# A change to a kernel

A Trainium2 kernel in Tile. Each change is traced through the code before it is run; then its result is given, and at the end why.

## The inputs

From the reference program:

~~~python
D_MODEL = 2048
BATCH = 1
SEQ = 256
DEPTH = 1
GRID_W = 64
D_ATTN = D_MODEL // 2
HEAD_DIM = 128
N_ATTN_HEADS = D_ATTN // HEAD_DIM
WIN_R = 8
WIN_C = 16
D_REC = D_MODEL - D_ATTN
REC_BLOCKS = 8
REC_BLOCK_W = D_REC // REC_BLOCKS
CONV_W = 4
C_RG = 8.0
D_IN_PROJ = 3 * D_ATTN + 2 * D_REC
D_FF = -(-8 * D_MODEL // (3 * 256)) * 256
D_PLE = 256
EPS = 1e-6
NEG_INF = -1e9
GLA_HEADS = 4
GLA_DK = 64
GLA_DV = 128
GLA_GATE_RANK = 16
GLA_TAU = 16.0
GLA_CHUNK = 64
DIL_HEADS = 12
DIL_PATTERNS = ((128, 1), (512, 4), (2048, 16))
ROPE_THETA = 500000.0
ROPE_DIM = HEAD_DIM // 4
MASK_VALUE = -1e30
PEER_HEADS = 8
PEER_NKEYS = 128
PEER_NEXPERTS = PEER_NKEYS * PEER_NKEYS
PEER_QDIM = 256
PEER_TOPK = 16
PEER_TOKEN_BLOCK = 128
GLA_QK_W = GLA_HEADS * GLA_DK
GLA_V_W = GLA_HEADS * GLA_DV
DIL_W = DIL_HEADS * HEAD_DIM
MIX_W = GLA_V_W + DIL_W
IN_SPLITS = (GLA_QK_W, GLA_QK_W, GLA_V_W, GLA_GATE_RANK, GLA_GATE_RANK, GLA_V_W, DIL_W, DIL_W, DIL_W)
IN_W = sum(IN_SPLITS)
def setup_inputs(seed=0):
    out = dict(first_inputs(seed))
    for name, value in second_inputs(seed + 1).items():
        if name != "x":
            out[name + "_2"] = value
    return out
def setup_inputs(seed=0):
    import zlib
    import numpy as np
    out = dict(_drawn_inputs(seed))
    spreads = {}
    factors = {'rpb': 4.123,
     'b_rg_a': 8.0,
     'b_rg_i': 8.0,
     'g_attn_out': 3.862,
     'g_rec_out': 3.746,
     'g_mix_post': 2.938,
     'g_ffn_pre': 3.043,
     'g_ffn_post': 3.99,
     'g_ple_pre': 7.586,
     'g_ple_post': 4.067,
     'norm1_g_2': 5.567,
     'gla_up_f_2': 3.262,
     'gla_bias_f_2': 6.991,
     'gla_up_b_2': 3.577,
     'gla_bias_b_2': 7.076,
     'gla_out_g_2': 25.692,
     'q_norm_g_2': 8.0,
     'k_norm_g_2': 8.0,
     'norm2_g_2': 33.68}
    for name, (base, spread) in spreads.items():
        noise = np.random.default_rng([zlib.crc32(name.encode()), seed]).standard_normal(out[name].shape)
        drawn = base * np.exp(spread * noise) if base else spread * noise
        out[name] = jnp.asarray(drawn.astype(out[name].dtype))
    for name, factor in factors.items():
        out[name] = (out[name] * factor).astype(out[name].dtype)
    return out
~~~

## The kernel

This version passes the check below. Parts that the changes do not touch are left out, as marked.

~~~python
from collections import deque
from contextlib import ExitStack
import concourse.bass as bass
import concourse.tile as tile
from concourse import mybir
from concourse._compat import with_exitstack
F32 = mybir.dt.float32
F32R = mybir.dt.float32r
BF16 = mybir.dt.bfloat16
U32 = mybir.dt.uint32
I32 = mybir.dt.int32
AF = mybir.ActivationFunctionType
ALU = mybir.AluOpType
AX = mybir.AxisListType
PSUM = bass.MemoryType.PSUM
DRAM = bass.MemoryType.DRAM
P = 128
S = 256
D = 2048
NK = D // P
EPS = 1e-6
DFF = 5632
NF = DFF // 512
BIG = 3.0e38
HSCALE = 128.0 ** -0.5
AHEAD = 20
NSLOT = 28
NEV = 7
LOOK = 3
MANUAL = ()
TCKW = {}
WIDE = 2
SKEW = 3
SC0 = 1.7
PB = 1.6
RES = 12
NFILL = 2
GP = 3
DP = 3
V_CW, V_CB, V_BA, V_BI, V_LAM = 0, 32, 40, 56, 72
V_GREC, V_GATT = 88, 96
V_GPRE, V_GFFN, V_GPLE, V_N1, V_N2 = 104, 120, 136, 152, 168
NV = 184
class Prog:
    def __init__(self):
        self.items = []
        self._pre = None
    def pre(self, fn):
        self._pre = fn
    def w(self, src, fn, cols=1024, pool_lo=False):
        self.items.append(("w", src, fn, cols, pool_lo, self._pre))
        self._pre = None
    def wm(self, srcs, fn):
        self.items.append(("wm", srcs, fn))
    def do(self, fn):
        self.items.append(("do", fn))
    def budget(self, b):
        self.items.append(("budget", b))
    def side(self, fn, alone=True):
        self.items.append(("side", fn, alone))
    def join(self):
        self.items.append(("join",))
@with_exitstack
def block_kernel(ctx, tc, a, out, stop=None):
    nc = tc.nc
    te, ve, sc, gp = nc.tensor, nc.vector, nc.scalar, nc.gpsimd
    const = ctx.enter_context(tc.tile_pool(name="const", bufs=1))
    wp = ctx.enter_context(tc.tile_pool(name="wp", bufs=4))
    act = ctx.enter_context(tc.tile_pool(name="act", bufs=NSLOT))
    ev = ctx.enter_context(tc.tile_pool(name="ev", bufs=NEV))
    sm = ctx.enter_context(tc.tile_pool(name="sm", bufs=2))
    ps = ctx.enter_context(tc.tile_pool(name="ps", bufs=4, space=PSUM))
    dr = ctx.enter_context(tc.tile_pool(name="dr", bufs=1, space=DRAM))
    cnt = [0]
    def nm(s):
        cnt[0] += 1
        return f"{s}_{cnt[0]}"
    def slot(shape, s, dt=F32):
        return act.tile(shape, dt, tag="s4", name=nm(s))
    def e2(shape, s, dt=F32):
        return ev.tile(shape, dt, tag="e2", name=nm(s))
    def small(shape, s, dt=F32, bufs=None):
        return sm.tile(shape, dt, tag=s, name=nm(s), bufs=bufs or 2)
    def junk():
        return ev.tile([P, 512], BF16, tag="junk", name=nm("junk"), bufs=2)
    def p_mm(s="mm"):
        return ps.tile([P, 512], F32, tag="mm", name=nm(s), bufs=4)
    def p_tp(shape, s="tp"):
        return ps.tile(shape, F32, tag="tp", name=nm(s), bufs=2)
    def p_at(shape, s="at"):
        return ps.tile(shape, F32, tag="at", name=nm(s), bufs=2)
    def f(ap):
        return ap.bitcast(F32)
    ident = const.tile([P, P], F32, name="ident")
    vec = const.tile([P, NV], F32, name="vec")
    iota = const.tile([P, P], F32, name="iota")
    ones2 = const.tile([P, 2], F32, name="ones2")
    mhalf = const.tile([P, 8], F32, name="mhalf")
    h = [const.tile([P, D], F32, name=f"h{m}") for m in range(2)]
    def hc(m, j):
        return h[m][:, j * 512:(j + 1) * 512]
    def rstd(ssq, n, width, name, r=None):
        t = small([P, n], name + "t")
        ve.tensor_reduce(t, ssq, axis=AX.X, op=ALU.add)
        t2 = small([P, n], name + "u")
        ve.tensor_scalar(t2, t, 1.0 / width, EPS, op0=ALU.mult, op1=ALU.add)
        r = small([P, n], name) if r is None else r
        gp.tensor_tensor(r, t2, mhalf[:, :n], op=ALU.pow)
        return r
    def rsqrt(r, x, n):
        g = small([P, n], "rsg", I32, bufs=4)
        y = small([P, n], "rsy", bufs=4)
        ve.tensor_single_scalar(g, x.bitcast(I32), 1, op=ALU.logical_shift_right)
        ve.tensor_scalar(r.bitcast(I32), g, -1.0, 1597463007.0, op0=ALU.mult, op1=ALU.add)
        for _ in range(3):
            ve.tensor_tensor(y, r, r, op=ALU.mult)
            ve.tensor_tensor(y, y, x, op=ALU.mult)
            ve.tensor_scalar(y, y, -0.5, 1.5, op0=ALU.mult, op1=ALU.add)
            ve.tensor_tensor(r, r, y, op=ALU.mult)
    def hilo(hi, lo, src, g=None):
        if g is None:
            sc.activation(hi, src, AF.Copy)
            ve.tensor_tensor(lo, src, f(hi), op=ALU.subtract)
        else:
            sc.activation(hi, src, AF.Copy, scale=g)
            ve.scalar_tensor_tensor(lo, src, g, f(hi), op0=ALU.mult, op1=ALU.subtract)
    def mm3(pt, xh, xl, wh, wl, first, last):
        te.matmul(pt, xh, wh, start=first, stop=False)
        te.matmul(pt, xh, wl, start=False, stop=False)
        te.matmul(pt, xl, wh, start=False, stop=last)
    prog = Prog()
    def gemm(blocks, kps, kall, src, xt, evac, pool_lo=False, state=None, ncol=512):
        state = {} if state is None else state
        for kp in kps:
            for b in blocks:
                def fn(wh, wl, kp=kp, b=b):
                    if kp == kall[0]:
                        state[b] = [p_mm(), p_mm()]
                    for jj in range(2):
                        for m in range(2):
                            xh, xl = xt(2 * kp + jj, m)
                            c = slice(jj * ncol, (jj + 1) * ncol)
                            mm3(state[b][m][:, :ncol], xh, xl, wh[:, c], wl[:, c],
                                kp == kall[0] and jj == 0, kp == kall[1] and jj == 1)
                prog.w(src(b, kp), fn, pool_lo=pool_lo)
                if kp == kall[1] and evac is not None:
                    prog.do(lambda b=b: evac(b, state[b]))
        return state
    emit = {}
    def units_m(b, kps, kall, xt, state, units, m):
        for kp, (wh, wl) in zip(kps, units):
            for jj in range(2):
                xh, xl = xt(2 * kp + jj, m)
                c = slice(jj * 512, (jj + 1) * 512)
                mm3(state[b][m], xh, xl, wh[:, c], wl[:, c],
                    kp == kall[0] and jj == 0, kp == kall[1] and jj == 1)
    def gemm_tail(b, kps, kall, src, xt, evac_m, bound=None):
        kps = list(kps)
        state = gemm([b], kps[:-SKEW], kall, src, xt, None)
        kps = kps[-SKEW:]
        def fn(units):
            for m in range(2):
                units_m(b, kps, kall, xt, state, units, m)
                if m == 1 and bound is not None:
                    bound.update(0, [0])
                evac_m(b, m, state[b][m])
                if bound is not None:
                    bound.rstd(m)
            if bound is not None:
                emit["fetch"](1)
                bound.update(0, [1])
                emit["fetch"](2)
                bound.update(0, [2, 3])
        prog.wm([src(b, kp) for kp in kps], fn)
    def gemm_head(b, kps, kall, src, xt, evac, bound, then=None):
        kps = list(kps)
        state = {}
        def fn(units):
            state[b] = [p_mm(), p_mm()]
            units_m(b, kps[:SKEW], kall, xt, state, units, 0)
            bound.update(1, range(4))
            while fillers:
                fillers.pop(0)()
            units_m(b, kps[:SKEW], kall, xt, state, units, 1)
            bound.stats()
        prog.wm([src(b, kp) for kp in kps[:SKEW]], fn)
        if then is not None:
            then()
        return gemm([b], kps[SKEW:], kall, src, xt, evac, state=state)
    fillers = []
    class Bound:
        def __init__(self, name, parts, nxt, xt, gcol, late=None):
            self.name, self.parts, self.nxt, self.xt, self.gcol = name, parts, nxt, xt, gcol
            self.late, self.r = late, {}
        def rstd(self, m):
            self.r[m] = rstd(st["post" + self.name][:, m:m + 1], 1, D, "p%d" % m + self.name)
        def update(self, m, js):
            for j in js:
                if j == 1 and self.late is not None:
                    self.late(m)
                ve.scalar_tensor_tensor(hc(m, j), self.parts[j][:, m], self.r[m], hc(m, j),
                                        op0=ALU.mult, op1=ALU.add)
                norm_T_m(self.xt, j, self.gcol, m)
        def stats(self):
            for m in range(2):
                stats(self.nxt, ms=[m])
                first_r(self.nxt, m)
    def both(evac_m):
        def e(b, pts):
            for m in range(2):
                evac_m(b, m, pts[m])
        return e
    class XT:
        def __init__(self, n):
            self.h, self.l, self.n = {}, {}, n
        def alloc(self, j):
            self.h[j] = slot([P, 4, S], "xh", F32R)
            self.l[j] = slot([P, 4, S], "xl", F32R)
            return self.h[j], self.l[j]
        def __call__(self, kt, m):
            j, i = divmod(kt, 4)
            c = slice(m * P, (m + 1) * P)
            return self.h[j][:, i, c], self.l[j][:, i, c]
    def norm_T(xt, j, gcol):
        xh, xl = xt.alloc(j)
        for q in range(2):
            pt = p_tp([P, 2, S])
            for i in range(2):
                kt = 4 * j + 2 * q + i
                for m in range(2):
                    te.transpose(pt[:, i, m * P:(m + 1) * P], h[m][:, kt * P:(kt + 1) * P], ident)
            for i in range(2):
                kt = 4 * j + 2 * q + i
                hilo(xh[:, 2 * q + i], xl[:, 2 * q + i], pt[:, i], vec[:, gcol + kt:gcol + kt + 1])
    def norm_T_m(xt, j, gcol, m):
        if m == 0:
            xt.alloc(j)
        xh, xl = xt.h[j], xt.l[j]
        c = slice(m * P, (m + 1) * P)
        pt = p_tp([P, 4, P])
        for i in range(4):
            te.transpose(pt[:, i], h[m][:, (4 * j + i) * P:(4 * j + i + 1) * P], ident)
        for i in range(4):
            kt = 4 * j + i
            hilo(xh[:, i, c], xl[:, i, c], pt[:, i], vec[:, gcol + kt:gcol + kt + 1])
    def block_T(xt, j, tok):
        xh, xl = xt.alloc(j)
        for q in range(2):
            pt = p_tp([P, 2, S])
            for i in range(2):
                for m in range(2):
                    te.transpose(pt[:, i, m * P:(m + 1) * P],
                                 tok[m][:, (2 * q + i) * P:(2 * q + i + 1) * P], ident)
            hilo(xh[:, 2 * q:2 * q + 2], xl[:, 2 * q:2 * q + 2], pt)
    def evac_scaled(dst, pts, r):
        sc.activation(dst[:, 0], pts[0], AF.Copy, scale=r[:, 0:1])
        return ve.tensor_scalar(dst[:, 1], pts[1], r[:, 1:2], None, op0=ALU.mult)
    def to_channels(tok, cols=4):
        pts = []
        for q in range(cols // 2):
            pt = p_tp([P, 2, S])
            for i in range(2):
                for m in range(2):
                    te.transpose(pt[:, i, m * P:(m + 1) * P],
                                 tok[:, m, (2 * q + i) * P:(2 * q + i + 1) * P], ident)
            pts.append(pt)
        return pts
    st = {}
    xt1 = XT(NK)
    def load0():
        nc.scalar.dma_start(vec, a["vec"])
        ve.memset(ones2, 1.0)
        ve.memset(mhalf, -0.5)
    def load_x():
        with tc.issue_after(st["dma"].ins):
            nc.sync.dma_start(ident, a["ident"])
            nc.sync.dma_start(iota, a["iota"])
            for m in range(2):
                nc.sync.dma_start(h[m], a["x"][m])
    def prep0(kp):
        j, o = divmod(2 * kp, 4)
        if o == 0:
            st["xT", j] = slot([P, 4, S], "xT0")
            xt1.alloc(j)
        t = st["xT", j]
        nc.sync.dma_start(t[:, o:o + 2], a["xT"][:, j, o:o + 2])
        for i in (o, o + 1):
            kt = 4 * j + i
            hilo(xt1.h[j][:, i], xt1.l[j][:, i], t[:, i], vec[:, V_GPRE + kt:V_GPRE + kt + 1])
    def stats(name, js=range(4), ms=range(2)):
        if name not in st:
            st[name] = small([P, 2, 4], "ss" + name, bufs=1)
        for j in js:
            for m in ms:
                sc.activation(junk(), hc(m, j), AF.Square, accum_out=st[name][:, m, j:j + 1])
    def first_r(name, m=None):
        if "r" + name not in st:
            st["r" + name] = small([P, 2], "r" + name, bufs=1)
        for m in (range(2) if m is None else [m]):
            rstd(st[name][:, m:m + 1], 1, D, "q" + name, st["r" + name][:, m:m + 1])
    load0()
    def make_s8():
        lam = vec[:, V_LAM:V_LAM + 16]
        ab, e, w, w2, po, t = (small([P, 16], "lam%d" % i, bufs=1) for i in range(6))
        ve.tensor_scalar(t, lam, -1.0, None, op0=ALU.mult)
        ve.tensor_tensor(ab, lam, t, op=ALU.min)
        sc.activation(e, ab, AF.Exp)
        ve.tensor_scalar(w, e, 2.0, None, op0=ALU.add)
        ve.reciprocal(w2, w)
        ve.tensor_tensor(w, e, w2, op=ALU.mult)
        ve.tensor_tensor(w2, w, w, op=ALU.mult)
        ve.memset(po, 1.0 / 19.0)
        for k in (17, 15, 13, 11, 9, 7, 5, 3, 1):
            ve.tensor_tensor(po, po, w2, op=ALU.mult)
            ve.tensor_scalar(po, po, 1.0 / k, None, op0=ALU.add)
        ve.scalar_tensor_tensor(po, po, 2.0, w, op0=ALU.mult, op1=ALU.mult)
        s8 = const.tile([P, 16], F32, name="s8")
        n8 = const.tile([P, 16], F32, name="n8")
        ve.scalar_tensor_tensor(s8, t, 0.0, po, op0=ALU.max, op1=ALU.add)
        ve.tensor_scalar(s8, s8, 8.0, None, op0=ALU.mult)
# ... lines 321 to 323 left out
    def rec_gen(g):
        xr, yg = st["xr", g], st["yg", g]
        if g == 0:
            with tc.issue_after(st["xr_evac"].ins):
                make_s8()
            yield 2.0
        xc = slot([P, 4, S], "xc")
        for q, pt in enumerate(to_channels(xr)):
            for i in range(2):
                n = 4 * g + 2 * q + i
                y = xc[:, 2 * q + i]
                x = pt[:, i]
                def cw(j, n=n):
                    return vec[:, V_CW + j * 8 + n:V_CW + j * 8 + n + 1]
# ... lines 338 to 345 left out
        for z in range(2):
# ... lines 347 to 350 left out
            for i in range(4):
                n = 4 * g + i
                pt = p_at([P, 2, S])
                te.matmul(pt[:, 0], wa[:, i, 0], xc[:, i], start=True, stop=True)
                te.matmul(pt[:, 1], wa[:, i, 1], xc[:, i], start=True, stop=True)
                zc = z * 8 + n
                sc.activation(rg[z][:, i], pt[:, 0], AF.Sigmoid, bias=vec[:, V_BA + zc:V_BA + zc + 1])
                sc.activation(ig[z][:, i], pt[:, 1], AF.Sigmoid, bias=vec[:, V_BI + zc:V_BI + zc + 1])
                yield 0.9
            gp.tensor_tensor(ig[z], ig[z], xc, op=ALU.mult)
        for z in range(2):
            av[z] = slot([P, 4, S], "av")
# ... lines 363 to 374 left out
        for z in range(2):
# ... lines 376 to 378 left out
            for i in range(4):
# ... lines 380 to 383 left out
                yield 0.6
            hs.append(hz)
        gy = slot([P, 4, S], "gy")
        for q, pt in enumerate(to_channels(yg)):
            sc.activation(gy[:, 2 * q:2 * q + 2], pt, AF.Gelu_apprx_tanh)
            yield 0.6
        gp.tensor_tensor(hs[0], hs[0], hs[1], op=ALU.add)
        ve.tensor_tensor(gy, gy, hs[0], op=ALU.mult)
        yield 1.1
# ... lines 393 to 403 left out
    def channel_sums(sqT):
        gp.tensor_tensor(sqT[:, 0:2], sqT[:, 0:2], sqT[:, 2:4], op=ALU.add)
        gp.tensor_tensor(sqT[:, 0], sqT[:, 0], sqT[:, 1], op=ALU.add)
    def token_sums(sqT, name, g):
        if name not in st:
            st[name] = small([P, 2, 2], name, bufs=1)
        pt = p_at([P, 2, 2])
        for m in range(2):
            te.matmul(pt[:, m], sqT[:, 0, m * P:(m + 1) * P], ones2, start=True, stop=True)
        ve.tensor_copy(st[name][:, :, g:g + 1], pt[:, :, 0:1])
    def softmax_rows(E, negm, s_sb, den):
        for m in range(2):
            sc.activation(E[:, m], s_sb[:, m], AF.Exp, bias=negm[:, m:m + 1], accum_out=den[:, m:m + 1])
    def scale_rows(E, den):
        rd = small([P, 2], "rden", bufs=4)
        ve.reciprocal(rd, den)
        for m in range(2):
            ve.tensor_scalar(E[:, m], E[:, m], rd[:, m:m + 1], None, op0=ALU.mult)
    def probs_T(E):
        pt = p_tp([P, 2, S])
        for kb in range(2):
            for m in range(2):
                te.transpose(pt[:, kb, m * P:(m + 1) * P], E[:, m, kb * P:(kb + 1) * P], ident)
        PT = e2([P, 2, S], "PT")
        sc.activation(PT, pt, AF.Copy)
        return PT
    def attend(v, i, PT):
        pt = p_at([P, S])
        for kb in range(2):
            te.matmul(pt, v[:, kb, i * P:(i + 1) * P], PT[:, kb], start=kb == 0, stop=kb == 1)
        return pt
    def attn1_gen(g):
# ... lines 436 to 438 left out
        for dst, srcb in ((qT, q), (kT, k)):
            for qq, pt in enumerate(to_channels(srcb)):
                if qq:
                    sc.activation(dst[:, 2:4], pt, AF.Copy)
                else:
                    ve.tensor_copy(dst[:, 0:2], pt)
                yield 0.6
# ... lines 446 to 448 left out
        def scores(i):
            if i % 2 == 0:
                bias[i // 2] = slot([P, 2, 2, S], "bias")
                nc.scalar.dma_start(bias[i // 2], a["bias"][2 * g + i // 2])
            pt = p_at([P, 2, S])
            for m in range(2):
                te.matmul(pt[:, m], qT[:, i, m * P:(m + 1) * P], kT[:, i], start=True, stop=True)
            s_sb = e2([P, 2, S], "s_sb")
            mx = small([P, 2], "mx", bufs=4)
            for m in range(2):
# ... lines 459 to 466 left out
        def values(i):
            pt = attend(v, i, PT.pop(i))
            n = 4 * g + i
            hilo(xh[:, i], xl[:, i], pt, vec[:, V_GATT + n:V_GATT + n + 1])
            sc.activation(sqT[:, i], pt, AF.Square)
        yield None
        for i in range(6):
# ... lines 474 to 476 left out
            if 1 <= i <= 4:
                PT[i - 1] = probs_T(pr.pop(i - 1))
                yield 0.3
            if i < 4:
                scores(i)
                yield 1.6
            yield None
        channel_sums(sqT)
        yield None
        yield None
        token_sums(sqT, "ssatt", g)
        yield 0.2
    def evac_in1(key):
        def ev1(b, pts):
            t = slot([P, 2, 512], key[0])
            r = st["rn0"]
            if key[0] == "q":
                if "rq" not in st:
                    st["rq"] = small([P, 2], "rq", bufs=1)
                    ve.tensor_scalar(st["rq"], r, HSCALE, None, op0=ALU.mult)
                r = st["rq"]
            st[key[0] + "_evac"] = evac_scaled(t, pts, r)
            st[key] = t
        return ev1
    order = [("yg", 0), ("xr", 0), ("yg", 1), ("xr", 1)]
    for g in range(2):
        order += [("q", g), ("k", g), ("v", g)]
    for b, key in enumerate(order):
        if b == 0:
            s0 = {}
            for kp in range(8):
                prog.pre(lambda kp=kp: prep0(kp))
                if kp == 6:
                    prog.do(load_x)
                if kp == 7:
                    prog.do(lambda: (stats("n0"), first_r("n0")))
                gemm([b], [kp], (0, 7), lambda b, kp: a["w_in"][b, kp], xt1, evac_in1(key), state=s0)
        else:
            gemm([b], range(8), (0, 7), lambda b, kp: a["w_in"][b, kp], xt1, evac_in1(key))
        if key[0] == "xr":
            prog.side(lambda g=key[1]: rec_gen(g))
        if key[0] == "v":
            prog.side(lambda g=key[1]: attn1_gen(g))
    prog.budget(1.4)
    gb = {}
    def load_gb(name):
        t = [slot([P, 2, 512], "gb") for _ in range(2)]
        for i in range(2):
            nc.scalar.dma_start(t[i], a["gb_" + name][i])
        gb[name] = t
    mix = {}
    prog.do(lambda: load_gb("mix"))
    def evac_rec(b, pts):
        if "rrec" not in st:
            st["rrec"] = rstd(st["ssrec"], 2, 1024, "rrec")
        mix[b] = slot([P, 2, 512], "mix")
        evac_scaled(mix[b], pts, st["rrec"])
    def post_sq(name, b, m, t):
        key = "post" + name
        if key not in st:
            st[key] = small([P, 2, 4], key, bufs=1)
        sc.activation(junk(), t, AF.Square, accum_out=st[key][:, m, b:b + 1])
    def times_g(name, b, dst, src, eng=None):
        (eng or ve).tensor_tensor(dst, src, gb[name][b // 2][:, b % 2], op=ALU.mult)
    def evac_att(b, m, pt):
        if "ratt" not in st:
            st["ratt"] = rstd(st["ssatt"], 2, 1024, "ratt")
        t = mix[b][:, m]
        ve.scalar_tensor_tensor(t, pt, st["ratt"][:, m:m + 1], t, op0=ALU.mult, op1=ALU.add)
        post_sq("mix", b, m, t)
        if b < 3:
            times_g("mix", b, t, t)
    gemm_w = lambda name: (lambda b, kp: a[name][b, kp])
    for b in range(4):
        if b == 0:
            prog.do(lambda: None)
        gemm([b], range(0, 4), (0, 3), gemm_w("w_out"), xtm, evac_rec)
    prog.join()
    xtf = XT(NK)
    pT = XT(2)
    ple = {}
    pdram = dr.tile([4, P, 2, 512], F32, name="pdram")
    def load_p():
        t = slot([P, 2, S], "pT")
        nc.scalar.dma_start(t, a["pT"])
        pT.h[0] = slot([P, 2, S], "ph", F32R)
        pT.l[0] = slot([P, 2, S], "pl", F32R)
        hilo(pT.h[0], pT.l[0], t)
    def proj(blocks, away=False):
        for n, b in enumerate(blocks):
            def fn(wh, wl, b=b, n=n):
                pts = [p_mm(), p_mm()] if n % 2 else [p_at([P, 512]), p_at([P, 512])]
                for jj in range(2):
                    for m in range(2):
                        xh, xl = pT(jj, m)
                        c = slice(jj * 512, (jj + 1) * 512)
                        mm3(pts[m], xh, xl, wh[:, c], wl[:, c], jj == 0, jj == 1)
                def evac():
                    t = slot([P, 2, 512], "ple")
                    for m in range(2):
                        sc.activation(t[:, m], pts[m], AF.Copy)
                    if away:
                        nc.scalar.dma_start(pdram[b], t)
                    else:
                        ple[b] = t
                fillers.append(evac)
            prog.w(a["w_proj"][b, 0], fn)
    def load_ple():
        for b in range(NFILL):
            ple[b] = slot([P, 2, 512], "ple")
            nc.scalar.dma_start(ple[b], pdram[b])
    prog.do(load_p)
    bound1 = Bound("mix", mix, "n1", xtf, V_GFFN, lambda m: times_g("mix", 3, mix[3][:, m], mix[3][:, m], gp))
    for b in range(3):
        gemm([b], range(4, 8), (4, 7), gemm_w("w_out"), xtm, both(evac_att))
    gemm_tail(3, range(4, 8), (4, 7), gemm_w("w_out"), xtm, evac_att, bound1)
    proj(range(0, NFILL), True)
    ffT = XT(44)
    gatep, tokp = {}, {}
    for b in range(NF):
        if b == 0:
            gate = gemm_head(b, range(8), (0, 7), gemm_w("w_gate"), xtf, None, bound1)
        else:
            gate = gemm([b], range(1), (0, 7), gemm_w("w_gate"), xtf, None)
            prog.do(lambda b=b: block_T(ffT, b - 1, tokp.pop(b - 1)))
            gemm([b], range(1, 8), (0, 7), gemm_w("w_gate"), xtf, None, state=gate)
        def evac_gate(b=b, gate=gate):
            gatep[b] = []
            for m in range(2):
                t = e2([P, 512], "silu")
                sc.activation(t, gate[b][m], AF.Silu, scale=st["rn1"][:, m:m + 1])
                gatep[b].append(t)
        prog.do(evac_gate)
        def evac_up(b, pts):
            tok = []
            for m in range(2):
                t = gatep[b][m]
                ve.scalar_tensor_tensor(t, pts[m], st["rn1"][:, m:m + 1], t, op0=ALU.mult, op1=ALU.mult)
                tok.append(t)
            tokp[b] = tok
        gemm([b], range(8), (0, 7), gemm_w("w_up"), xtf, evac_up)
    ffo = {}
    prog.do(lambda: load_gb("ffn"))
    xtp = XT(NK)
    def evac_down(b, m, pt):
        if m == 0:
            ffo[b] = slot([P, 2, 512], "ffo")
        post_sq("ffn", b, m, pt)
        if b < 3:
            times_g("ffn", b, ffo[b][:, m], pt)
        else:
            down_last[m] = pt
    down_last = {}
    bound2 = Bound("ffn", ffo, "n2", xtp, V_GPLE,
                   lambda m: times_g("ffn", 3, ffo[3][:, m], down_last[m]))
    for b in range(3):
        down = gemm([b], range(1), (0, 21), gemm_w("w_down"), ffT, None)
        if b == 0:
            prog.do(lambda: block_T(ffT, NF - 1, tokp.pop(NF - 1)))
# ... lines 636 to 642 left out
    def evac_pgate(b, m, pt):
        t = e2([P, 512], "sig")
        sc.activation(t, pt, AF.Sigmoid, scale=st["rn2"][:, m:m + 1])
        t2 = ple[b][:, m]
        ve.tensor_tensor(t2, t2, t, op=ALU.mult)
        post_sq("ple", b, m, t2)
        if b < 3:
            times_g("ple", b, t2, t2)
# ... lines 651 to 656 left out
    def load_gla():
        st["gc"] = slot([P, 7, P], "gc")
        nc.scalar.dma_start(st["gc"], a["gla_c"])
        st["updiag"] = slot([P, 2, 512], "updiag")
        nc.scalar.dma_start(st["updiag"], a["updiag"])
        st["outg"] = slot([P, 512], "outg")
        nc.scalar.dma_start(st["outg"], a["outg"])
    prog.do(load_gla)
    gdp = {}
    def gd_unit(u):
        def fn(wh, wl):
            if u == 0:
                gdp["p"] = p_mm()
            for i in range(8):
                kt = 8 * u + i
                j, k = divmod(kt, 4)
                xh, xl = xt2.h[j][:, k], xt2.l[j][:, k]
                c = slice(i * P, (i + 1) * P)
                pt = gdp["p"][:, :S]
                te.matmul(pt, wh[:, c], xh, start=kt == 0, stop=False)
                te.matmul(pt, wl[:, c], xh, start=False, stop=False)
                te.matmul(pt, wh[:, c], xl, start=False, stop=kt == 15)
        return fn
    def evac_gd():
        st["gdT"] = e2([P, S], "gdT")
        ve.tensor_copy(st["gdT"], gdp["p"][:, :S])
    def evac_in2(key):
        def e(b, pts):
            t = slot([P, 2, 512], key[0])
            if key[0] == "ra":
                for m in range(2):
                    sc.activation(t[:, m], pts[m], AF.Silu, scale=st["rn3"][:, m:m + 1])
                    gp.tensor_tensor(t[:, m], t[:, m], st["outg"], op=ALU.mult)
            else:
                evac_scaled(t, pts, st["rn3"])
            st[key] = t
        return e
# ... lines 694 to 713 left out
        for _ in range(GP):
# ... lines 715 to 736 left out
    def gla_qk_gen():
        qk = st["qk", 0]
        st["inc"] = {}
        for m in range(2):
# ... lines 741 to 768 left out
            M = slot([P, 4, P], "M")
# ... lines 770 to 848 left out
    def load_dil():
        st["qkg"] = slot([P, 2, P], "qkg")
        nc.scalar.dma_start(st["qkg"], a["qkg"])
        st["cs"] = slot([P, 2, 2, 16], "cs")
        nc.scalar.dma_start(st["cs"], a["rope"])
        st["dm"] = slot([P, 2, 2, S], "dm")
        nc.scalar.dma_start(st["dm"], a["dil"])
# ... lines 856 to 887 left out
        for _ in range(DP):
            yield None
        xT = slot([P, 4, S], "dT")
        for q, pt in enumerate(to_channels(x)):
# ... lines 892 to 955 left out
    def evac_out2(b, pts):
        for m in range(2):
            ve.tensor_tensor(hc(m, b), hc(m, b), pts[m], op=ALU.add)
        norm_T(xt3, b, V_N2)
        stats("n4", js=[b])
        if b == 3:
            first_r("n4")
    xt3 = XT(NK)
# ... lines 964 to 970 left out
    gdram = dr.tile([S, P, P], F32, name="gdram")
    top = {}
    def load_peer():
        for i in range(2):
            t = slot([P, 8, P], "subT")
            nc.scalar.dma_start(t, a["subT"][i])
            st["subT", i] = t
        st["I"] = slot([P, 3, 2, P], "I")
    prog.do(load_peer)
    def evac_query(b, pts):
        t = slot([P, 2, 512], "qry")
        evac_scaled(t, pts, st["rn4"])
        st["qry", b] = t
    def top16(vals, idx, src, tmp):
        ve.max(vals[:, 0:8], src)
        ve.max_index(idx[:, 0:8], vals[:, 0:8], src)
        ve.match_replace(tmp, vals[:, 0:8], src, -BIG)
        ve.max(vals[:, 8:16], tmp)
        ve.max_index(idx[:, 8:16], vals[:, 8:16], tmp)
    NC = 4 * 16 + 12 * 4
    def route_gen(b):
        qry = st["qry", b]
        qT = slot([P, 4, S], "qryT")
        for q, pt in enumerate(to_channels(qry)):
# ... lines 995 to 1002 left out
        for m in range(2):
# ... lines 1004 to 1007 left out
            s_sb = e2([P, 4, P], "scores")
            sc.activation(s_sb, pt, AF.Copy)
            for x in range(4):
                tmp = small([P, P], "toptmp")
# ... lines 1012 to 1017 left out
        for m in range(2):
            for hh in range(2):
                cand = e2([P, 2, NC], "cand")
                r1, r2 = vals[:, m, 2 * hh], vals[:, m, 2 * hh + 1]
                ve.tensor_tensor(cand[:, 0, 0:64].rearrange("p (a b) -> p a b", a=4),
# ... lines 1023 to 1029 left out
        top_s, best = best, small([P, 2, 2, 16], "be")
        ve.tensor_tensor(best, top_s, top_s[:, :, :, 0:1].to_broadcast([P, 2, 2, 16]), op=ALU.subtract)
        sc.activation(best, best, AF.Exp)
        den = small([P, 2, 2], "rtd")
        ve.tensor_reduce(den, best, axis=AX.X, op=ALU.add)
        rd = small([P, 2, 2], "rtr")
        ve.reciprocal(rd, den)
        hs = slice(2 * b * 16, (2 * b + 2) * 16)
        def dst(i):
            return st["I"][:, i, :, hs].rearrange("p m (a s) -> p m a s", a=2)
        ve.tensor_tensor(dst(2), best, rd[:, :, :, None].to_broadcast([P, 2, 2, 16]), op=ALU.mult)
        yield 0.8
        rr = e2([P, 4, 2, 2, 16], "rr", U32)
        ve.tensor_single_scalar(rr[:, 0], pos, 4, op=ALU.logical_shift_right)
        ve.tensor_single_scalar(rr[:, 1], pos, 15, op=ALU.bitwise_and)
        ve.tensor_single_scalar(rr[:, 2], pos, 2, op=ALU.logical_shift_right)
        ve.tensor_single_scalar(rr[:, 3], pos, 3, op=ALU.bitwise_and)
        rf4 = e2([P, 6, 2, 2, 16], "rf")
        ve.tensor_copy(rf4[:, 0:4], rr)
        ve.tensor_scalar(rf4[:, 2], rf4[:, 2], -12.0, None, op0=ALU.add)
        ve.tensor_tensor(rf4[:, 4], rf4[:, 0], rf4[:, 2], op=ALU.max)
        ve.tensor_scalar(rf4[:, 5], rf4[:, 4], 4.0, None, op0=ALU.is_lt)
        ve.tensor_tensor(rf4[:, 1], rf4[:, 1], rf4[:, 3], op=ALU.subtract)
        ve.tensor_tensor(rf4[:, 1], rf4[:, 1], rf4[:, 5], op=ALU.mult)
        ve.tensor_tensor(rf4[:, 5], rf4[:, 1], rf4[:, 3], op=ALU.add)
        yield 1.6
        for c in range(2):
            rf = rf4[:, 4 + c]
            for m in range(2):
                eq = e2([P, 2, 16, 16], "eq")
                for hh in range(2):
                    ve.tensor_tensor(eq[:, hh], rf[:, m, hh, :, None].to_broadcast([P, 16, 16]),
# ... lines 1062 to 1066 left out
    NB = 8
    def scatter_gen():
        T = slot([P, 3, S], "IT")
        for i in range(3):
            pt = p_tp([P, 2, P])
            for m in range(2):
                te.transpose(pt[:, m], st["I"][:, i, m], ident)
            ve.tensor_copy(T[:, i], pt)
            yield 0.4
        gh = slot([P, 2, S], "gh", F32R)
        sc.activation(gh[:, 0], T[:, 2], AF.Copy)
        ve.tensor_tensor(gh[:, 1], T[:, 2], f(gh[:, 0]), op=ALU.subtract)
        io = iota[:, None, :].to_broadcast([P, NB, P])
        def bc(t, t0, n=NB):
            return t[:, t0:t0 + n, None].to_broadcast([P, n, P])
        def place(t0, A, Bs):
            gs = slot([P, NB, P], "gs")
            for q in range(NB // 2):
                pt = (p_at if q % 2 else p_tp)([P, 2, 2, P])
                for i in range(2):
                    t = 2 * q + i
                    te.matmul(pt[:, i], A[:, t], Bs[t // 4][:, t % 4], start=True, stop=True)
                sc.activation(gs[:, 2 * q:2 * q + 2], pt[:, :, 0], AF.Copy)
                ve.tensor_tensor(gs[:, 2 * q:2 * q + 2], gs[:, 2 * q:2 * q + 2], pt[:, :, 1], op=ALU.add)
                if q % 2:
                    yield 0.8
            nc.scalar.dma_start(gdram[t0:t0 + NB].rearrange("t a b -> a t b"), gs)
        prev = None
        for t0 in range(0, S, NB):
            A = slot([P, NB, P], "A", F32R)
            E = slot([P, NB, P], "E")
# ... lines 1098 to 1100 left out
            n = NB // 2
            for i in range(2):
                for j in range(n):
                    sc.activation(Bs[i][:, j, 1], E[:, n * i + j], AF.Copy,
                                  scale=f(gh[:, 1, t0 + n * i + j:t0 + n * i + j + 1]))
                ve.tensor_tensor(Bs[i][:, :, 0], E[:, n * i:n * i + n], bc(f(gh[:, 0]), t0 + n * i, n), op=ALU.mult)
                yield 1.0
            if prev:
                yield from place(*prev)
            ve.tensor_tensor(A, io, bc(T[:, 0], t0), op=ALU.is_equal)
            yield 1.2
            prev = (t0, A, Bs)
        yield None
        yield from place(*prev)
    prog.budget(PB)
    for b in range(4):
        gemm([b], range(8), (0, 7), gemm_w("w_query"), xt3, evac_query)
        prog.side(lambda b=b: route_gen(b))
    prog.side(scatter_gen)
    NEB = 32
    Hb = {}
    hdram = dr.tile([max(AHEAD - RES, 1), P, 2, 512], F32, name="hdram")
    def evac_H(b, pts):
        t = slot([P, 2, 512], "H")
        for m in range(2):
            sc.activation(t[:, m], pts[m], AF.Gelu_apprx_tanh, scale=st["rn4"][:, m:m + 1])
        if RES <= b < AHEAD:
            nc.scalar.dma_start(hdram[b - RES], t)
        else:
            Hb[b] = t
    def H_items(b, pool_lo=False):
        gemm([b], range(8), (0, 7), gemm_w("down"), xt3, evac_H, pool_lo=pool_lo)
    wt = XT(128)
    def gates(i):
        for b in (2 * i, 2 * i + 1):
            if RES <= b < AHEAD:
                Hb[b] = slot([P, 2, 512], "H")
                nc.scalar.dma_start(Hb[b], hdram[b - RES])
            g = slot([P, 2, 512], "G")
            for m in range(2):
                nc.scalar.dma_start(g[:, m], gdram[m * P:(m + 1) * P, 4 * b:4 * b + 4].rearrange("t a b -> t (a b)"))
            ve.tensor_tensor(g, g, Hb[b], op=ALU.mult)
            block_T(wt, b, [g[:, 0], g[:, 1]])
    def evac_up_m(b, m, pt):
        ve.tensor_tensor(hc(m, b), hc(m, b), pt, op=ALU.add)
    def evac_last(b, m, pt):
        evac_up_m(b, m, pt)
        nc.sync.dma_start(out[m, :, b * 512:(b + 1) * 512], hc(m, b))
    def up_src(b, kp):
        return a["up"][kp // 4, b, kp % 4]
    for b in range(AHEAD):
        H_items(b)
    prog.join()
    nxt = AHEAD
    order = list(range(0, RES // 2)) + list(range(AHEAD // 2, NEB // 2)) + list(range(RES // 2, AHEAD // 2))
    prog.do(lambda: gates(order[0]))
    for n, i in enumerate(order):
        last = n == NEB // 2 - 1
        for _ in range(2):
            if nxt < NEB:
                H_items(nxt)
                nxt += 1
        for b in range(4):
            kps, kall = range(4 * i, 4 * i + 4), (4 * i, 4 * i + 3)
            if last and b == 3:
                gemm_tail(b, kps, kall, up_src, wt, evac_last)
            else:
                gemm([b], kps, kall, up_src, wt, both(evac_last if last else evac_up_m))
            if b == 1 and not last:
                prog.do(lambda i=order[n + 1]: gates(i))
    if MANUAL:
        ctx.enter_context(tc.manual_schedule(engines={getattr(mybir.EngineType, e) for e in MANUAL}))
    items = prog.items
    ws = []
    for it in items:
        if it[0] == "w":
            ws.append(it)
        elif it[0] == "wm":
            ws += [("w", src, None, 1024, False, None) for src in it[1]]
    ready = {}
    state = {"next": 0}
    def fetch(n):
        while state["next"] < min(n, len(ws)):
            _, src, _, cols, pool_lo, pre = ws[state["next"]]
            if pre is not None:
                pre()
            raw = wp.tile([P, 1024], F32, tag="raw", name=nm("raw"))
            hi = wp.tile([P, 1024], F32R, tag="whi", name=nm("whi"))
            lo = wp.tile([P, 1024], F32R, tag="wlo", name=nm("wlo"))
            st["dma"] = nc.sync.dma_start(raw[:, :cols], src)
            sc.activation(hi[:, :cols], raw[:, :cols], AF.Copy)
            eng = gp if pool_lo and state["next"] % 2 else ve
            eng.tensor_tensor(lo[:, :cols], raw[:, :cols], f(hi[:, :cols]), op=ALU.subtract)
            ready[state["next"]] = (hi, lo)
            state["next"] += 1
    emit["fetch"] = lambda k: fetch(emit["n"] + k)
    sides = deque()
    budget, credit, n = 1.3, 0.0, 0
    def advance(credit, forced=False):
        k = 0
        while k < min(len(sides), WIDE):
            if k and sides[k][1]:
                break
            if not hasattr(sides[k][0], "__next__"):
                sides[k] = (sides[k][0](), sides[k][1])
            paused = False
            while credit > 0 or forced:
                try:
                    c = next(sides[k][0])
                except StopIteration:
                    del sides[k]
                    break
                if c is None:
                    paused = True
                    break
                credit -= c
            else:
                break
            if paused:
                k += 1
        return credit
    for it in items:
        if it[0] == "w":
            fetch(n + LOOK)
            it[2](*ready.pop(n))
            n += 1
            credit = advance(min(credit + budget, 2 * budget))
        elif it[0] == "wm":
            k = len(it[1])
            fetch(n + k)
            units = [ready.pop(n + i) for i in range(k)]
            n += k
            emit["n"] = n
            it[2](units)
            credit = advance(min(credit + k * budget, 2 * budget))
        elif it[0] == "do":
            it[1]()
        elif it[0] == "budget":
            budget = it[1]
        elif it[0] == "side":
            sides.append((it[1], it[2]))
        elif it[0] == "join":
            k = 0
            while sides:
                advance(0.0, True)
                k += 1
            if k:
                print("join: rounds", k, "at unit", n)
_OUTS = [((2, 128, 2048), "float32")]
def _layout(x):
    import numpy as np
    f32 = np.float32
    def pack(w, groups=None, width=512):
        k, n = w.shape
        if groups is not None:
            w = w[:, groups]
            n = w.shape[1]
        w = w.reshape(k // 256, 2, 128, n // width, width)
        return np.ascontiguousarray(w.transpose(3, 0, 2, 1, 4)).reshape(n // width, k // 256, 128, 2 * width)
    def rng(a, n):
        return list(range(a, a + n))
    d = {}
    xx = x["x"][0]
    d["x"] = xx.reshape(2, 128, D)
    d["xT"] = np.ascontiguousarray(xx.T.reshape(4, 4, 128, S).transpose(2, 0, 1, 3))
    d["pT"] = np.ascontiguousarray(x["p"][0, 0].T.reshape(2, 128, S).transpose(1, 0, 2))
    d["ident"] = np.eye(128, dtype=f32)
    vec = np.zeros((128, NV), f32)
    def chans(v):
        return v.reshape(-1, 128).T
# ... lines 1271 to 1280 left out
    q, k, v, xr, yg = (1024 * i for i in range(5))
    cols = []
    for g in range(2):
        cols += rng(yg + 512 * g, 512) + rng(xr + 512 * g, 512)
    for g in range(2):
        for o in (q, k, v):
            cols += rng(o + 512 * g, 512)
    d["w_in"] = pack(x["w_in"][0], cols)
    wg = np.stack([x["w_rg_a"][0], x["w_rg_i"][0]])
    d["w_rg"] = np.ascontiguousarray(wg.reshape(2, 2, 2, 4, 128, 128).transpose(2, 1, 4, 3, 0, 5))
# ... lines 1291 to 1310 left out
    w2 = x["w_in_2"][0]
    cols = rng(0, 512) + rng(512, 512) + rng(1056, 512)
    for g in range(3):
        for o in (1568, 3104, 4640):
# ... lines 1315 to 1356 left out
def kernel(**inputs):
# ... lines 1358 to 1363 left out
    for name, v in d.items():
        v = np.ascontiguousarray(v)
        arrays[f"in_{name}"] = v
        aps[name] = nc.dram_tensor(f"in_{name}", v.shape, mybir.dt.from_np(v.dtype), kind="ExternalInput").ap()
    o = nc.dram_tensor("out_0", (2, 128, D), F32, kind="ExternalOutput").ap()
# ... lines 1369 to 1373 left out
~~~

## The check

Each version is built for the chip and then run in the instruction-level simulator with its race detector on. The run must end, and the outputs must be finite and agree with the reference within bounds. A version can fail by a data race, a semaphore race, a deadlock, NaN or inf, wrong values, a read of memory that it has not written, or a refusal by the build. The simulator fills memory that was never written with NaN and refuses most reads of bytes that still belong to an earlier tile. Tile gives a tile its slot at its first write; tiles of one tag take their slots in the order in which the code first writes them, while other ready work may be reordered; a deadlock over slots is found when the kernel is built.

## Change 1, to the kernel above

~~~diff
--- before.py
+++ after.py
@@ -35,6 +35,7 @@
 PB = 1.6
 RES = 12
 NFILL = 2
+WARM = 9
 GP = 3
 DP = 3
 V_CW, V_CB, V_BA, V_BI, V_LAM = 0, 32, 40, 56, 72
@@ -47,8 +48,8 @@
         self._pre = None
     def pre(self, fn):
         self._pre = fn
-    def w(self, src, fn, cols=1024, pool_lo=False):
-        self.items.append(("w", src, fn, cols, pool_lo, self._pre))
+    def w(self, src, fn, cols=1024):
+        self.items.append(("w", src, fn, cols, self._pre))
         self._pre = None
     def wm(self, srcs, fn):
         self.items.append(("wm", srcs, fn))
@@ -129,7 +130,7 @@
         te.matmul(pt, xh, wl, start=False, stop=False)
         te.matmul(pt, xl, wh, start=False, stop=last)
     prog = Prog()
-    def gemm(blocks, kps, kall, src, xt, evac, pool_lo=False, state=None, ncol=512):
+    def gemm(blocks, kps, kall, src, xt, evac, state=None, ncol=512):
         state = {} if state is None else state
         for kp in kps:
             for b in blocks:
@@ -142,7 +143,7 @@
                             c = slice(jj * ncol, (jj + 1) * ncol)
                             mm3(state[b][m][:, :ncol], xh, xl, wh[:, c], wl[:, c],
                                 kp == kall[0] and jj == 0, kp == kall[1] and jj == 1)
-                prog.w(src(b, kp), fn, pool_lo=pool_lo)
+                prog.w(src(b, kp), fn)
                 if kp == kall[1] and evac is not None:
                     prog.do(lambda b=b: evac(b, state[b]))
         return state
@@ -271,22 +272,40 @@
         nc.scalar.dma_start(vec, a["vec"])
         ve.memset(ones2, 1.0)
         ve.memset(mhalf, -0.5)
-    def load_x():
-        with tc.issue_after(st["dma"].ins):
+        sc.activation(small([P, 2], "warm"), ones2, AF.Copy)
+        z = e2([P, 512], "z", BF16)
+        ve.memset(z, 0.0)
+        pt = p_at([P, 512])
+        for _ in range(WARM):
+            te.matmul(pt, z[:, :P], z, start=True, stop=True)
+    def load_x(i):
+        m, j = divmod(i, 4)
+        nc.sync.dma_start(hc(m, j), a["x"][m, :, j * 512:(j + 1) * 512])
+        if i == 0:
             nc.sync.dma_start(ident, a["ident"])
             nc.sync.dma_start(iota, a["iota"])
-            for m in range(2):
-                nc.sync.dma_start(h[m], a["x"][m])
+        stats("n0", [j], [m])
+        if i == 7:
+            first_r("n0")
     def prep0(kp):
         j, o = divmod(2 * kp, 4)
         if o == 0:
             st["xT", j] = slot([P, 4, S], "xT0")
             xt1.alloc(j)
         t = st["xT", j]
-        nc.sync.dma_start(t[:, o:o + 2], a["xT"][:, j, o:o + 2])
-        for i in (o, o + 1):
+        def load(i0, i1):
+            nc.sync.dma_start(t[:, i0:i1], a["xT"][:, j, i0:i1])
+        def split(i):
             kt = 4 * j + i
             hilo(xt1.h[j][:, i], xt1.l[j][:, i], t[:, i], vec[:, V_GPRE + kt:V_GPRE + kt + 1])
+        if kp == 0:
+            load(0, 1)
+            split(0)
+            st["pre1"] = lambda: (load(1, 2), split(1))
+        else:
+            load(o, o + 2)
+            split(o)
+            split(o + 1)
     def stats(name, js=range(4), ms=range(2)):
         if name not in st:
             st[name] = small([P, 2, 4], "ss" + name, bufs=1)
@@ -506,10 +525,12 @@
             s0 = {}
             for kp in range(8):
                 prog.pre(lambda kp=kp: prep0(kp))
+                gemm([b], [kp], (0, 7), lambda b, kp: a["w_in"][b, kp], xt1, None, state=s0)
+        elif b == 1:
+            for kp in range(8):
+                prog.pre(lambda kp=kp: load_x(kp))
                 if kp == 6:
-                    prog.do(load_x)
-                if kp == 7:
-                    prog.do(lambda: (stats("n0"), first_r("n0")))
+                    prog.do(lambda ev=evac_in1(order[0]): ev(0, s0[0]))
                 gemm([b], [kp], (0, 7), lambda b, kp: a["w_in"][b, kp], xt1, evac_in1(key), state=s0)
         else:
             gemm([b], range(8), (0, 7), lambda b, kp: a["w_in"][b, kp], xt1, evac_in1(key))
@@ -1128,8 +1149,8 @@
             nc.scalar.dma_start(hdram[b - RES], t)
         else:
             Hb[b] = t
-    def H_items(b, pool_lo=False):
-        gemm([b], range(8), (0, 7), gemm_w("down"), xt3, evac_H, pool_lo=pool_lo)
+    def H_items(b):
+        gemm([b], range(8), (0, 7), gemm_w("down"), xt3, evac_H)
     wt = XT(128)
     def gates(i):
         for b in (2 * i, 2 * i + 1):
@@ -1176,21 +1197,25 @@
         if it[0] == "w":
             ws.append(it)
         elif it[0] == "wm":
-            ws += [("w", src, None, 1024, False, None) for src in it[1]]
+            ws += [("w", src, None, 1024, None) for src in it[1]]
     ready = {}
     state = {"next": 0}
     def fetch(n):
         while state["next"] < min(n, len(ws)):
-            _, src, _, cols, pool_lo, pre = ws[state["next"]]
+            _, src, _, cols, pre = ws[state["next"]]
             if pre is not None:
                 pre()
             raw = wp.tile([P, 1024], F32, tag="raw", name=nm("raw"))
             hi = wp.tile([P, 1024], F32R, tag="whi", name=nm("whi"))
             lo = wp.tile([P, 1024], F32R, tag="wlo", name=nm("wlo"))
-            st["dma"] = nc.sync.dma_start(raw[:, :cols], src)
-            sc.activation(hi[:, :cols], raw[:, :cols], AF.Copy)
-            eng = gp if pool_lo and state["next"] % 2 else ve
-            eng.tensor_tensor(lo[:, :cols], raw[:, :cols], f(hi[:, :cols]), op=ALU.subtract)
+            parts = [slice(0, cols)] if state["next"] else [slice(0, 512), slice(512, cols)]
+            for i, c in enumerate(parts):
+                if i:
+                    st.pop("pre1")()
+                nc.sync.dma_start(raw[:, c], src[:, c])
+            for c in parts:
+                sc.activation(hi[:, c], raw[:, c], AF.Copy)
+                ve.tensor_tensor(lo[:, c], raw[:, c], f(hi[:, c]), op=ALU.subtract)
             ready[state["next"]] = (hi, lo)
             state["next"] += 1
     emit["fetch"] = lambda k: fetch(emit["n"] + k)
~~~

### Trace

1. The hunks, in the diff's order.
 - `WARM = 9`: a module constant.
 - `Prog.w`, `gemm`, `H_items`: `pool_lo` removed. A "w" item becomes `("w", src, fn, cols, pre)`.
 - `load0`: a dead ACT copy into `small([P, 2], "warm")`, a zeroed BF16 tile `z` of tag e2, and 9 matmuls into one `p_at` tile (tag at).
 - `load_x(i)`: eight slice loads of `h`, with `ident` and `iota` at i = 0, one `stats` column each, and `first_r` at i = 7. The `issue_after` edge goes.
 - `prep0`: at kp 0 the xT load and its split are cut in two, the second half kept in `st["pre1"]`.
 - Order loop: block 0 loses its evac; block 1 carries `load_x` as pre and a `do` before kp 6 that evacuates block 0.
 - `fetch`: five-field unpacking; unit 0 loads raw in two halves; lo always on `ve`; `st["dma"]` gone.

2. Tuples. "w" now has five fields, and the "wm" expansion `("w", src, None, 1024, None)` also has five. `_, src, _, cols, pre = ws[...]` unpacks five. The consumer uses `it[2](*ready.pop(n))`, and index 2 is still `fn`. Printed callers of `gemm` pass `state=` and `ncol` by keyword, so dropping `pool_lo` from the middle shifts nothing. Callers in the cut ranges are not visible.

3. Do the new lines of `load0` read anything unwritten? `ve.memset(ones2, 1.0)` stands before `sc.activation(small([P, 2], "warm"), ones2, AF.Copy)`, so Tile orders DVE before ACT. `ve.memset(z, 0.0)` precedes the matmuls. `z` is [128, 512] BF16, 1024 bytes in a 2 KiB e2 slot. `e2`, `p_at` and `small` are defined above the call `load0()`.

4. Are the matmuls legal? `z[:, :P]` is [128, 128] stationary and `z` is [128, 512] moving, both BF16 in SBUF. Output is 512 fp32, exactly one 2 KiB bank, the maximum that the Trainium skill's PSUM page gives for one matmul. Each has `start=True`, so the bits of that bank are cleared and the data overwritten; nothing accumulates. The nine writes are on one engine, and that page has matmuls complete in program order. No other engine touches `pt`.

5. Could that bank or those slots stay held? `pt` is a local with nine accessors, all of which run; its release depends on those only. The next `p_at` tiles arise in `rec_gen`, with two slots. A leftover set bit does no harm: the printed `p_at` users begin with `start=True` or `start=kb == 0`. SBUF grows only by the two tiny "warm" slots; the sm total cannot be formed from the printed lines.

6. Unit 0 by hand. The first `fetch(3)` is at n = 0. Item 0's pre runs `prep0(0)`: j = 0, o = 0, `st["xT", 0]` is made, `xt1.alloc(0)` makes xh and xl, `load(0, 1)` fills t[:, 0:1], `split(0)` writes xh[:, 0] and xl[:, 0], and `st["pre1"]` is set. Then parts = [0:512], [512:1024]. At i = 0 raw[:, 0:512] is loaded; at i = 1 `st.pop("pre1")()` runs `load(1, 2)` and `split(1)`, and raw[:, 512:1024] follows. Both halves of hi and lo are written afterwards. The matmuls of kp 0 read `xt(0, m)`, `xt(1, m)` and both column halves: all written.

7. Does the closure in `pre1` bind the wrong t, j or o? `prep0` makes fresh locals per call, and the lambda runs within the same fetch. `state["next"]` is 0 only once, so `pop` is called once. At kp = 1, o = 2: `load(2, 4)`, split(2), split(3). At kp = 7, 14 = 3·4 + 2: j = 3, o = 2. All 16 k-tiles are covered.

8. s4 slot order: t, xh, xl are first written in the order t (DMA), xh (ACT), xl (DVE), then the next j. Twelve of 28 slots by the end of block 0, with the xT0 tiles released after their splits. No wait there points to a later tile.

9. Is `load_x` complete before the block 0 evacuation asks for `rn0`? Block 1 is units 8 to 15, item 8+i carrying `load_x(i)`. Unit n calls `fetch(n + 3)`, which fetches through item n+2. Item 8 is fetched at n = 6, item 12 at n = 10, item 15 at n = 13. The `do` stands between units 13 and 14, so `load_x(7)` has already run `first_r("n0")`, and `st["rn0"]` exists and is written before `r = st["rn0"]`. Had LOOK been 1, it would have been missing; with `LOOK = 3` it is met exactly in time.

10. Values of `rn0`. i = 0..7 gives (m, j) = (0,0)…(0,3), (1,0)…(1,3); each loads `a["x"][m, :, j*512:(j+1)*512]` into `hc(m, j)`, then `stats("n0", [j], [m])` squares that slice with `accum_out` to column [m, j]. `first_r` at i = 7 reduces four written columns for each m. `st["ssn0"]` is only a tag; the dictionary key is "n0" in both functions.

11. `prog.pre` then `prog.do` at kp 6: `do` does not touch `_pre`, so `load_x(6)` still attaches to the following `w`. The lambda's default evaluates `evac_in1(order[0])`, key ("yg", 0), at once, before `order` is rebound later. `s0[0]` was filled at unit 0, and block 1 writes `s0[1]`.

12. PSUM tag mm, four slots: block 0 takes two, block 1 two at unit 8, block 2 two at unit 16. Block 0 is evacuated before unit 14, after its last matmul at unit 7. Does that evacuation need block 2? It needs `rn0`, which rests on x DMAs, ACT, DVE and GpSimd pow only. Four suffice and no cycle forms. Its sums have stop at kp 7, since `kall` is still (0, 7).

13. Consumers of moved data. `ident` is loaded at i = 0 (n = 6), and its first printed reader is `to_channels` in `rec_gen`, queued after block 1. `rec_gen` reads `st["yg", 0]` and `st["xr_evac"].ins`, set by the evacuations at units 14 and 15. The printed reader of `st["dma"]` was removed with its writer.

14. Weight slots: at unit n item n+2 is fetched, reusing the slot of item n−2, whose matmuls are already emitted. The stats on ACT between items wait for DMAs on the sync queue, none of which needs a later ACT result beyond an earlier raw's release.

15. Weighing: no fault stands. The riskiest new access is the block 0 evacuation reading `st["rn0"]` before unit 14; it is closed by `fetch(n + LOOK)` at n = 13, which runs `load_x(7)`. Unseen lines leave a small residue. Forecast: the version should pass.

Verdict before the run: it passes the check (chance of passing: 93 in 100).

### Result

The version passed the check.

## Why change 1 passed

A near version read memory that it had not written, or went out of bounds:

~~~text
RuntimeError: Attempt to read data for sbuf tensor xT0_4_102 (id: 15) accessed memory that's uninitialized
~~~

From that version to this one:

~~~diff
--- before.py
+++ after.py
@@ -294,12 +294,17 @@
             xt1.alloc(j)
         t = st["xT", j]
-        if kp == 0:
-            nc.sync.dma_start(t[:, 0:1], a["xT"][:, 0, 0:1])
-            st["pre1"] = lambda: nc.sync.dma_start(t[:, 1:2], a["xT"][:, 0, 1:2])
-        else:
-            nc.sync.dma_start(t[:, o:o + 2], a["xT"][:, j, o:o + 2])
-        for i in (o, o + 1):
+        def load(i0, i1):
+            nc.sync.dma_start(t[:, i0:i1], a["xT"][:, j, i0:i1])
+        def split(i):
             kt = 4 * j + i
             hilo(xt1.h[j][:, i], xt1.l[j][:, i], t[:, i], vec[:, V_GPRE + kt:V_GPRE + kt + 1])
+        if kp == 0:
+            load(0, 1)
+            split(0)
+            st["pre1"] = lambda: (load(1, 2), split(1))
+        else:
+            load(o, o + 2)
+            split(o)
+            split(o + 1)
     def stats(name, js=range(4), ms=range(2)):
         if name not in st:
~~~

The place that could break most easily is unit 0, where half of the kp 0 load, one of the four k-tiles of the first xT tile, arrives late. `prep0(0)` loads only `t[:, 0:1]` and splits only that part. `st["pre1"] = lambda: (load(1, 2), split(1))` keeps the second load and its reader together, and `st.pop("pre1")()` in `fetch` runs them before `ready[0]` is filled. So xh and xl for k-tile 1 are written before the matmuls of kp 0 read them.

The near version deferred only the DMA of `t[:, 1:2]`. Its loop `for i in (o, o + 1):` still called `hilo` for i = 1 at once, so ScalarE and VectorE read bytes that no instruction emitted so far had written. Tile takes dependencies from the traced order, and a later load is then no producer for an earlier read. The message names an uninitialized read of tile `xT0_4_102`. `nm` numbers `warm`, `z` and `at` of `load0` first, so `xT0_4` is the tile that `prep0(0)` makes, and its only read with no earlier load is that of `hilo` at i = 1.

The second risk is `st["rn0"]`. `fetch(n + LOOK)` at n = 13 fetches through item 15, whose pre runs `load_x(7)` and `first_r("n0")`, before the `do` that stands ahead of unit 14 evacuates block 0.

The trace in hindsight. The forecast was right. Step 6 decided it, following `load(1, 2)` and `split(1)` together through the pop; step 9 recounts correctly: item 15 at n = 13, evacuation before unit 14.

Step 2 is false in "pass `state=` and `ncol` by keyword": no printed call of `gemm` passes `ncol`. Step 5 is false in "the printed `p_at` users begin with `start=True` or `start=kb == 0`": `proj` also takes `p_at([P, 512])` tiles and starts through `mm3` with `jj == 0`. Neither changes the outcome.

Step 15 ranks the `rn0` read as riskiest, while the near version broke at the deferred xT load. The pass settles, for the simulator, the unseen `gemm` callers (step 2) and the sm space left open in step 5. A run on a chip: not run.

To carry over. When a load is split and part of it deferred into a callback, check that every reader of the deferred part is emitted after the deferred load, inside that callback or after it, and that the callback runs before the first consumer.
